# A change to a kernel

A Trainium2 kernel in raw Bass. Each change is traced through the code before it is run; then its result is given, and at the end why.

## The inputs

From the reference program:

~~~python
D_MODEL = 2048
BATCH = 1
SEQ = 512
DEPTH = 1
HEAD_DIM = 64
ATTN_HEADS = 16
ATTN_KV_HEADS = 4
ATTN_GROUP = ATTN_HEADS // ATTN_KV_HEADS
ATTN_WIDTH = ATTN_HEADS * HEAD_DIM
KV_WIDTH = ATTN_KV_HEADS * HEAD_DIM
WINDOW = 128
BLOCK = 128
RWKV_HEADS = 16
RWKV_HEAD_SIZE = 64
RWKV_WIDTH = RWKV_HEADS * RWKV_HEAD_SIZE
DECAY_RANK = 64
ICLR_RANK = 64
VRES_RANK = 32
GATE_RANK = 160
SHIFT_WIDTH = 3 * RWKV_WIDTH + DECAY_RANK + ICLR_RANK + GATE_RANK
FFN_HIDDEN = -(-8 * D_MODEL // (3 * 256)) * 256
IN_SPLITS = (ATTN_WIDTH, KV_WIDTH, KV_WIDTH, SHIFT_WIDTH, D_MODEL, D_MODEL)
N_IN = sum(IN_SPLITS)
NORM_EPS = 1e-5
LNX_EPS = 64e-5
kernel_name = 'hybrid_swa_sink_alibi_rwkv7_gated_swiglu'
_drawn_inputs = setup_inputs
def setup_inputs(seed: int = 0) -> dict:
    key = jax.random.key(seed)
    ks = jax.random.split(key, 32)
    L, D, C = DEPTH, D_MODEL, RWKV_WIDTH
    def nrm(k, shape, scale):
        return jax.random.normal(k, shape, jnp.float32) * scale
    def uni(k, shape, lo, hi):
        return jax.random.uniform(k, shape, jnp.float32, lo, hi)
    return {
        'x': nrm(ks[0], (BATCH, SEQ, D), 1.0),
        'norm_mix': 1.0 + nrm(ks[1], (L, D), 0.02),
        'norm_ffn': 1.0 + nrm(ks[2], (L, D), 0.02),
        'norm_final': 1.0 + nrm(ks[3], (D,), 0.02),
        'w_in': nrm(ks[4], (L, D, N_IN), D ** -0.5),
        'attn_sinks': nrm(ks[5], (L, ATTN_HEADS), 0.5),
        'tshift_mix': uni(ks[6], (L, SHIFT_WIDTH), 0.0, 1.0),
        'decay_up': nrm(ks[7], (L, DECAY_RANK, C), 0.1 * DECAY_RANK ** -0.5),
        'decay_bias': uni(ks[8], (L, C), -5.0, 1.0),
        'iclr_up': nrm(ks[9], (L, ICLR_RANK, C), 0.1 * ICLR_RANK ** -0.5),
        'iclr_bias': nrm(ks[10], (L, C), 0.1),
        'gate_up': nrm(ks[11], (L, GATE_RANK, C), GATE_RANK ** -0.5),
        'k_k': 0.85 + nrm(ks[12], (L, C), 0.05),
        'k_a': 1.0 + nrm(ks[13], (L, C), 0.05),
        'r_k': nrm(ks[14], (L, RWKV_HEADS, RWKV_HEAD_SIZE), 0.1),
        'lnx_w': 1.0 + nrm(ks[15], (L, C), 0.02),
        'lnx_b': nrm(ks[16], (L, C), 0.02),
        'vres_down': nrm(ks[17], (L - 1, D, VRES_RANK), D ** -0.5),
        'vres_mix': uni(ks[18], (L - 1, VRES_RANK), 0.0, 1.0),
        'vres_up': nrm(ks[19], (L - 1, VRES_RANK, C), VRES_RANK ** -0.5),
        'vres_bias': 1.0 + nrm(ks[20], (L - 1, C), 0.1),
        'w_branch_attn': nrm(ks[21], (L, ATTN_WIDTH, D), ATTN_WIDTH ** -0.5),
        'w_branch_rwkv': nrm(ks[22], (L, C, D), C ** -0.5),
        'w_out': nrm(ks[23], (L, D, D), D ** -0.5),
        'ffn_gate': nrm(ks[24], (L, D, FFN_HIDDEN), D ** -0.5),
        'ffn_up': nrm(ks[25], (L, D, FFN_HIDDEN), D ** -0.5),
        'ffn_down': nrm(ks[26], (L, FFN_HIDDEN, D), FFN_HIDDEN ** -0.5),
    }
def setup_inputs(seed=0):
    import zlib
    import numpy as np
    out = dict(_drawn_inputs(seed))
    spreads = {}
    factors = {'norm_mix': 4.288,
     'norm_ffn': 13.488,
     'norm_final': 25.405,
     'attn_sinks': 154.244,
     'decay_up': 22.786,
     'iclr_up': 4.41,
     'iclr_bias': 4.307,
     'k_k': 45.403,
     'k_a': 3.442,
     'lnx_w': 64.0,
     'lnx_b': 64.0}
    for name, (base, spread) in spreads.items():
        noise = np.random.default_rng([zlib.crc32(name.encode()), seed]).standard_normal(out[name].shape)
        drawn = base * np.exp(spread * noise) if base else spread * noise
        out[name] = __import__('jax').numpy.asarray(drawn.astype(out[name].dtype))
    for name, factor in factors.items():
        out[name] = (out[name] * factor).astype(out[name].dtype)
    return out
~~~

## The kernel

This version passes the check below. Parts that the changes do not touch are left out, as marked.

~~~python
import math
from contextlib import ExitStack
import numpy as np
import concourse.bass as bass
from concourse import mybir
P = 128
D_MODEL, T_SEQ = 2048, 512
KD = D_MODEL // P
HEADS, HD = 16, 64
KV_HEADS = 4
GROUP = HEADS // KV_HEADS
WIDTH = HEADS * HD
KV_WIDTH = KV_HEADS * HD
PAIRS = WIDTH // P
BLOCK = 128
OPERAND_ALIGN = 1024
NB = T_SEQ // BLOCK
# ... lines 18 to 25 left out
DECAY_RANK, ICLR_RANK, GATE_RANK = 64, 64, 160
FFN_HIDDEN = -(-8 * D_MODEL // (3 * 256)) * 256
# ... lines 28 to 71 left out
class Arena:
    def __init__(self, nc, at):
        self.nc, self.at = nc, at
    def __call__(self, name, shape, dt=mybir.dt.float32):
        size = int(np.prod(shape)) * (1 if dt == mybir.dt.uint8 else 4)
        t = self.nc.alloc_sbuf_tensor_at(name, [P] + list(shape), dt, offset=self.at)
        self.at += -(-size // 32) * 32
        return t
def build_layer(nc, xT, w_slots, w_ups, w_gu, w_down, norms, pair_cst, low_mu,
                sinks, consts, scan_lq, level_masks, att_cst, out):
    f32, f32r, u8 = mybir.dt.float32, mybir.dt.float32r, mybir.dt.uint8
    ALU, ACT = mybir.AluOpType, mybir.ActivationFunctionType
    AX = mybir.AxisListType.X
    MUL, ADD, SUB = ALU.mult, ALU.add, ALU.subtract
    V, A, PE = nc.vector, nc.scalar, nc.tensor
    gates_dram = nc.dram_tensor("gates_dram", (4 * PAIRS, P, T_SEQ), f32, kind="Internal").ap()
    y_dram = nc.dram_tensor("y_dram", (2 * PAIRS, P, T_SEQ), f32, kind="Internal").ap()
# ... lines 89 to 91 left out
    ident, ones, head_ones, head_mean, head_center = (cst[:, i, :] for i in range(5))
    norm_g = small("norm_g", [3, KD])
    keep = Arena(nc, -(-small.at // OPERAND_ALIGN) * OPERAND_ALIGN)
    raw = [keep(f"raw{s}", [SLOT]) for s in range(2)]
    whi = [keep(f"whi{s}", [SLOT], f32r) for s in range(2)]
    wlo = [keep(f"wlo{s}", [SLOT], f32r) for s in range(2)]
    H_hi = keep("H_hi", [KD, T_SEQ], f32r)
    H_lo = keep("H_lo", [KD, T_SEQ], f32r)
    front = Arena(nc, keep.at)
# ... lines 101 to 107 stand in the diff
    X = start("X", [KD, T_SEQ])
    sq = [start(f"sq{i}", [T_SEQ]) for i in range(5)]
    sqsum = start("sqsum", [T_SEQ])
    qkv = Arena(nc, front.at)
    qT = [qkv(f"qT{g}", [GROUP, T_SEQ]) for g in range(STAGES)]
    vtok = [qkv(f"vtok{g}", [NB, P]) for g in range(STAGES)]
    assert qkv.at <= start.at
    att = Arena(nc, start.at)
    kT = [att(f"kT{g}", [T_SEQ]) for g in range(STAGES)]
    vT = [att(f"vT{g}", [T_SEQ]) for g in range(STAGES)]
    pT = att("pT", [2, 2, T_SEQ])
    yatt = [att(f"yatt{g}", [GROUP, T_SEQ]) for g in range(STAGES)]
    att_const = att("att_const", [2 * BLOCK + HEADS])
    dist = att_const[:, 0:2 * BLOCK]
    slopes = att_const[:, 2 * BLOCK:2 * BLOCK + HEADS]
    sink = att("sink", [HEADS])
# ... lines 124 to 129 stand in the diff
    rw = Arena(nc, front.at)
    scanlq = rw("scanlq", [T_SEQ + 3 * P])
    scan_mask = scanlq[:, 0:T_SEQ]
    lq_mask = scanlq[:, T_SEQ:T_SEQ + 3 * P]
    masks = rw("masks", [P + LEVELS * HALF], u8)
    lq_keep = rw("lq_keep", [3 * P], u8)
    cp_all = rw("cp_all", [PAIRS, NCST])
    cp = [rw(f"cp{i}", [NCST]) for i in range(2)]
    middle, carry = rw("middle", [NB]), rw("carry", [NB])
    kbuf, rbuf, vbuf = (rw(n, [T_SEQ]) for n in ("kbuf", "rbuf", "vbuf"))
    grow, csum, a_in, icl = (rw(n, [T_SEQ]) for n in ("grow", "csum", "a_in", "icl"))
# ... lines 141 to 146 stand in the diff
    Ln = rw("Ln", [2, NB, CHUNK])
    Y = rw("Y", [2, NB, P])
    masks_f32 = Y[:].rearrange("p e t n -> p (e t n)")[:, 0:P + LEVELS * HALF]
    Xc = Lt[:, 0]
    join_x, join_w = (Lt[:, i].rearrange("p t n -> p (t n)")[:, 0:NB * CHUNK] for i in range(2))
# ... lines 152 to 159 stand in the diff
    block_of, place_in = rw("block_of", [P // BASE]), rw("place_in", [BASE])
    column, partial, inverse = (
        a_in[:, i * UNITS * BASE:(i + 1) * UNITS * BASE].rearrange("p (w n) -> p w n", w=UNITS)
        for i in range(3))
    spread = rbuf[:].rearrange("p (w i k) -> p w i k", w=UNITS, i=BASE)
    back = Arena(nc, keep.at)
    M_hi, M_lo = back("M_hi", [KD, T_SEQ], f32r), back("M_lo", [KD, T_SEQ], f32r)
    late = Arena(nc, back.at)
    rstd = late("rstd", [T_SEQ])
# ... lines 169 to 187 left out
    assert max(rw.at, att.at, early.at, late.at, fend.at) <= nc.sbuf_usable_end
    with ExitStack() as ctx:
        def sem(name):
            return ctx.enter_context(nc.semaphore(name))
        dense = [ctx.enter_context(nc.psum_tensor(f"dense{i}", [P, T_SEQ], f32)) for i in range(2)]
        R = [ctx.enter_context(nc.psum_tensor(f"work{i}", [P, T_SEQ], f32)) for i in range(6)]
# ... lines 194 to 203 left out
        rows_loaded = [sem(f"rows_loaded{g}") for g in range(KD // 2)]
        sq_ready, ss_done = sem("sq_ready"), sem("ss_done")
        sq_used = sem("sq_used")
        ms_ready, rms_ready = sem("ms_ready"), sem("rms_ready")
        h_hi_ready, h_lo_ready = sem("h_hi_ready"), sem("h_lo_ready")
        low_ready, shifted = sem("low_ready"), sem("shifted")
        vt_done, vtok_ready = sem("vt_done"), sem("vtok_ready")
        scores_done, stats_ready, exp_done = sem("scores_done"), sem("stats_ready"), sem("exp_done")
        probs_ready, pt_done, pt_read = sem("probs_ready"), sem("pt_done"), sem("pt_read")
# ... lines 213 to 218 stand in the diff
            sem("ksq_ready"), sem("kn_done"), sem("kn_read"), sem("kn_root"))
        prep_ready, bonus_done, bonus_read = sem("prep_ready"), sem("bonus_done"), sem("bonus_read")
        tok_done, tok_read, g_done, g_read = (
            sem("tok_done"), sem("tok_read"), sem("g_done"), sem("g_read"))
        xb_read = sem("xb_read")
        l_read = sem("l_read")
        ln_done, ln_read, lv_done, lv_read = (
            sem("ln_done"), sem("ln_read"), sem("lv_done"), sem("lv_read"))
        x_done, x_read, w1_done, w1_read = (
# ... lines 228 to 241 left out
        yb_hi, attn_lo, rwkv_lo, rows_free = sem("yb_hi"), sem("attn_lo"), sem("rwkv_lo"), sem("rows_free")
# ... lines 243 to 269 left out
        def by_block(ap):
            return ap.rearrange("p (t n) -> p t n", t=NB)
# ... lines 272 to 276 left out
        def second_halves(ap, level):
            dims = "p t" if len(ap.shape) == 3 else "p"
            split = ap.rearrange(f"{dims} (g two n) -> {dims} g two n", two=2, n=2 << level)
            return split[:, :, :, 1, :] if len(ap.shape) == 3 else split[:, :, 1, :]
        def wide(ap, n):
            return ap.unsqueeze(1).to_broadcast([P, n, ap.shape[-1]])
# ... lines 283 to 294 left out
        def _(sp):
# ... lines 296 to 303 left out
            for g in range(KD // 2):
                sp.dma_start(X[:, 2 * g:2 * g + 2, :],
                             xT[2 * g:2 * g + 2].rearrange("k p t -> p k t")).then_inc(rows_loaded[g], 16)
# ... lines 307 to 311 left out
            sp.dma_start(cst[:], consts).then_inc(cst_loaded, 16)
            load(index(0, 2, 2))
            sp.dma_start(lowmu[:], low_mu).then_inc(att_loaded, 16)
            sp.dma_start(att_const[:], att_cst).then_inc(att_loaded, 16)
            sp.dma_start(sink[:], sinks).then_inc(att_loaded, 16)
            for n in range(3, RW0 + 2):
                load(index(0, 2, n))
            sp.wait_ge(pv_read, STAGES * NB)
            sp.wait_ge(yatt_stored, 16 * STAGES)
# ... lines 321 to 330 stand in the diff
                        sp.wait_ge(y_fin, p)
                        sp.dma_start(y_dram[p + PAIRS - 1], bonus[:]).then_inc(y_stored, 16)
# ... lines 333 to 339 stand in the diff
                end = min(2 * h + 2, KD - 1)
                sp.dma_start(ystage[:, 2 * h:end, :], y_dram[2 * h:end].rearrange("k p t -> p k t")
                             ).then_inc(rows_loaded[h], 16)
            for s in range(2):
                sp.wait_ge(gate_stored[s], 16 * (2 * PAIRS + 1))
            for m in range(2):
                sp.dma_start(gin[m][:], gates_dram[2 * m:2 * m + 2].rearrange("k p t -> p k t")
                             ).then_inc(gin_loaded[m], 16)
            with sp.Fori(1, KD // 2) as i:
# ... lines 349 to 400 left out
        def _(pool):
            def low_part(ix, cols=SLOT):
# ... lines 403 to 405 left out
                for i in range(LOW_PIECES):
                    at = slice(i * piece, (i + 1) * piece)
                    done = nc.gpsimd.tensor_tensor(wlo[s][:, at], raw[s][:, at],
                                                   whi[s][:, at].bitcast(f32), SUB)
# ... lines 410 to 418 left out
            for k in range(SPLIT_ROW, KD - 1):
                pool.wait_ge(yb_hi, k + 1)
                nc.gpsimd.tensor_tensor(H_lo[:, k, :], ystage[:, k, :], H_hi[:, k, :].bitcast(f32), SUB
# ... lines 422 to 440 left out
        def _(act):
# ... lines 442 to 448 left out
            def copy(dst, src, scale=1.0):
                return A.activation(dst, src, ACT.Copy, scale=scale)
            def split(ix, cols=SLOT):
# ... lines 452 to 455 left out
                copy(whi[s][:, 0:cols], raw[s][:, 0:cols]).then_inc(hi_ready, 1)
            act.wait_ge(warm, 1)
            copy(tmp1[:, 0:1], proj[:, 0:1])
            act.wait_ge(norms_loaded, 16)
            def hi_part(k):
                act.wait_ge(rows_loaded[k // 2], 16)
                copy(H_hi[:, k, :], X[:, k, :], norm_g[:, 0, k:k + 1]).then_inc(h_hi_ready, 1)
            def square(k):
                if k >= 5:
                    act.wait_ge(sq_used, k - 4)
                A.activation(sq[k % 5][:], X[:, k, :], ACT.Square).then_inc(sq_ready, 1)
            def first_split(s, q):
# ... lines 468 to 470 left out
                copy(whi[s][:, at], raw[s][:, at]).then_inc(first_hi if q < 3 else hi_ready, 1)
# ... lines 472 to 483 left out
            copy(kT[0][:], dense[0][:]).then_inc(evacuated, 1)
# ... lines 485 to 488 left out
            copy(vT[0][:], dense[1][:]).then_inc(evacuated, 1)
            act.wait_ge(ms_ready, 1)
            A.activation(rstd1[:], rstd1[:], ACT.Sqrt).then_inc(rms_ready, 1)
            for n in range(2, ATT_TILES):
                split(index(0, 2, n + 2))
            for g in range(STAGES):
# ... lines 495 to 498 left out
                def exps(d, e):
                    W = 2 * (g * NB + d) + e
                    act.wait_ge(stats_ready, W + 1)
                    for h in range(GROUP):
                        p_h = probs[W % 4][:, h, first_key(d):2 * BLOCK]
                        A.activation(p_h, p_h, ACT.Exp,
                                     bias=negmax[W % 4][:, h:h + 1],
                                     accum_out=rowsum[W % 4][:, h:h + 1])
                    A.activation(sinkexp[W % 4][:], sinkexp[W % 4][:], ACT.Exp).then_inc(exp_done, 1)
                def turned(d, e):
                    act.wait_ge(pt_done, 2 * (g * NB + d) + e + 5)
                    if d:
                        copy(pT[:, e, 0, :], R[5][:])
                    copy(pT[:, e, 1, :], R[0][:]).then_inc(pt_read, 1)
                act.wait_ge(vt_done, g + 1)
                copy(vtok[g][:], by_block(R[0][:])).then_inc(vtok_ready, 1)
# ... lines 515 to 517 left out
                for d in range(NB):
# ... lines 519 to 524 left out
                        for e in range(2):
                            exps(d + 1, e)
                    fill("probs1")
                    act.wait_ge(pv_done, D + 1)
                    copy(yatt[g][:, :, d * BLOCK:(d + 1) * BLOCK],
                         R[5][:].rearrange("p (h t) -> p h t", h=GROUP)).then_inc(pv_read, 1)
                    fill("out")
                act.wait_ge(pv_read, (g + 1) * NB)
                act.dma_start(y_dram[g * GROUP:(g + 1) * GROUP].rearrange("k p t -> p k t"),
                              yatt[g][:]).then_inc(yatt_stored, 16)
# ... lines 535 to 541 stand in the diff
                    p = i * 2 + u
                    c = cp[u]
                    def front_tile(j):
                        split(index(i, 2 * RW_TILES, RW0 + u * RW_TILES + j + 2))
                    def gate_step(tile, k):
                        if k < KD - 1:
                            return
                        n, s, _ = index(i, 2 * RW_TILES, RW0 + u * RW_TILES + 3 + tile)
                        if n == MERGE0 - 1:
                            act.wait_ge(tile_done, MERGE0)
                            for row in range(PAIRS, SPLIT_ROW):
                                act.wait_ge(rows_loaded[row // 2], 32)
                                copy(H_hi[:, row, :], ystage[:, row, :]).then_inc(yb_hi, 1)
                        split(index(i, 2 * RW_TILES, RW0 + u * RW_TILES + 3 + tile + 2))
                        act.wait_ge(evacuated, n + 3)
                        A.activation(gout[tile % 2][:], gout[tile % 2][:], ACT.Sigmoid
                                     ).then_inc(gate_ready, 1)
                        act.wait_ge(gate_ready, p * 4 + tile + 1)
                        act.dma_start(gates_dram[p * 4 + tile], gout[tile % 2][:]
                                      ).then_inc(gate_stored[tile % 2], 16)
                    fill = Fill(gate_step)
                    front_tile(0)
                    act.wait_ge(cp_ready, p + 1)
                    act.wait_ge(ups_done, p + 3)
                    A.activation(grow[:], R[0][:], ACT.Sigmoid, bias=c[:, C_DB:C_DB + 1]
                                 ).then_inc(up_read, 1)
# ... lines 568 to 573 stand in the diff
                    A.activation(grow[:], csum[:], ACT.Exp, scale=LAMBDA).then_inc(exps_ready, 1)
                    A.activation(carry[:, 0:NB - 1], carry[:, 0:NB - 1], ACT.Exp, scale=-LAMBDA)
                    front_tile(1)
                    act.wait_ge(kn_read, p + 1)
                    A.activation(tmp1[:], tmp1[:], ACT.Sqrt).then_inc(kn_root, 1)
                    front_tile(2)
                    fill("prep")
                    for bank, dst, count in ((R[1], btok, 1), (R[2], ktok, 2), (R[0], vtk, 3)):
                        act.wait_ge(tok_done, p * 3 + count)
                        copy(dst[:], by_block(bank[:])).then_inc(tok_read, 1)
                    fill("tok")
                    for w in range(2 * NB):
                        act.wait_ge(g_done, p * (2 * NB) + w + 1)
                        copy(Lt[:, w % 2, w // 2, :], g_bank(w)[:, 0:P]).then_inc(l_read, 1)
                    fill("gram")
                    fill("solve")
                    for e in range(2):
                        act.wait_ge(ln_done, p * 2 + e + 1)
                        for c in heads:
                            copy(Ln[c, e], by_block(RL[e][c, :])[:, :, c])
# ... lines 594 to 600 stand in the diff
                        copy(W1[:], R_half(RW)).then_inc(w1_read, 1)
                        act.wait_ge(x_done, p * SOLVE_LEVELS + level + 1)
                        for e in range(2):
                            done = copy(Xc[heads[e], :, heads[0]], of_head(RX[0], e))
                        done.then_inc(x_read, 1)
                        fill("level_a")
                        fill("level_b")
                    act.wait_ge(join_w_done, p + 1)
                    copy(join_w, R[4][:, 0:NB * CHUNK]).then_inc(join_w_read, 1)
                    act.wait_ge(join_x_done, p + 1)
                    for e in range(2):
                        done = copy(join_x[heads[e]], R[3][0:CHUNK, e * NB * CHUNK:(e + 1) * NB * CHUNK])
# ... lines 613 to 615 left out
                    for t in range(NB):
                        if t + 1 < NB:
                            act.wait_ge(s_ready, p * NB + t + 1)
                            copy(SA[:], S[:], carry[:, t:t + 1]).then_inc(sa_ready, 1)
                        act.wait_ge(m2_done, p * NB + t + 1)
                        copy(utok[:, t, :], R[3][:, 0:P]).then_inc(u_ready, 1)
                        if t:
                            fill("u")
                            fill("state")
                        fill("rhs")
                    fill("u")
                    fill("state")
                    act.wait_ge(y_done, p + 1)
                    copy(kkbuf[:], R[5][:])
                    A.activation(tmp1[:], R[5][:], ACT.Square).then_inc(y_read, 1)
                    if p == PAIRS - 1:
# ... lines 632 to 638 stand in the diff
            for k in range(SPLIT_ROW, KD - 1):
                act.wait_ge(rows_loaded[k // 2], 32)
                copy(H_hi[:, k, :], ystage[:, k, :]).then_inc(yb_hi, 1)
            act.wait_ge(y_fin, PAIRS)
            copy(H_hi[:, KD - 1, :], bonus[:]).then_inc(yb_hi, 1)
            with act.Fori(0, KD // 2) as i:
                for u in range(2):
                    m = i * 2 + u
                    split(index(i, 2, MERGE0 + u + 2))
                    act.wait_ge(mrg_ready, m + 1)
                    copy(tile_of(M_hi, m), mrg[u][:]).then_inc(m_hi_ready, 1)
            with act.Fori(0, KD // 2) as i:
                for u in range(2):
# ... lines 652 to 656 left out
                    A.activation(sqx[:], x2[u][:], ACT.Square).then_inc(x2sq_ready, 1)
                    copy(tile_of(H_hi, m), x2[u][:], norm_g[:, 1, bass.ds(m, 1)]).then_inc(x2_hi, 1)
            act.wait_ge(ms2_ready, 1)
            A.activation(rstd[:], rstd[:], ACT.Sqrt).then_inc(rms2_ready, 1)
            def hidden(g, t, cols):
                for u in range(2):
                    if u == 1:
                        hn = g * FG + t
                        act.wait_ge(gate_n_ready, hn + 1)
                        A.activation(gate_s[:], gate_n[:], ACT.Silu).then_inc(silu_ready, 1)
                    split(ffn_index(g, t, u + 2), cols)
                    if u == 1:
                        act.wait_ge(hid_ready, hn + 1)
                        copy(tile_of(G_hi, t), hid[:]).then_inc(g_hi_ready, 1)
            def last_square(m):
                act.wait_ge(fin_ready, m + 1)
                act.wait_ge(acc_ready, m + KD + 1)
                A.activation(fsq[:], tile_of(resid, m), ACT.Square).then_inc(fsq_ready, 1)
# ... lines 675 to 691 left out
            for m in range(POOL_OUT):
                done = copy(resid[:, m, :], resid[:, m, :], norm_g[:, 2, m:m + 1])
            done.then_inc(weighted, 1)
            for h in range(2):
                act.wait_ge(tail_fin, h + 1)
                A.activation(tail_sq[:, time_half[h]], resid[:, KD - 1, time_half[h]], ACT.Square
                             ).then_inc(tail_squared, 1)
                act.wait_ge(tail_mean, h + 1)
                A.activation(tail_ms[h], tail_ms[h], ACT.Sqrt).then_inc(tail_root, 1)
                act.wait_ge(tail_spread, h + 1)
                copy(tail_scale[:, time_half[h]], R[1][:, time_half[h]]).then_inc(scale_copied, 1)
        @block.vector
        def _(dve):
# ... lines 705 to 709 left out
            V.memset(proj[:, 0:1], 0.0).then_inc(warm, 1)
            dve.wait_ge(norms_loaded, 16)
            V.memset(sqsum[:], 0.0)
            def first_low(s, q):
# ... lines 714 to 718 left out
                V.tensor_tensor(wlo[s][:, at], raw[s][:, at], whi[s][:, at].bitcast(f32), SUB
# ... lines 720 to 724 left out
            for q in range(4):
                first_low(0, q)
                for k in range(4 * q, 4 * q + 4):
                    dve.wait_ge(h_hi_ready, k + 1)
                    V.scalar_tensor_tensor(H_lo[:, k, :], X[:, k, :], norm_g[:, 0, k:k + 1],
                                           H_hi[:, k, :].bitcast(f32), MUL, SUB).then_inc(h_lo_ready, 1)
# ... lines 731 to 737 left out
            V.tensor_tensor(wlo[0][:], raw[0][:], whi[0][:].bitcast(f32), SUB).then_inc(lo_ready, 1)
# ... lines 739 to 741 left out
            V.tensor_scalar(rstd1[:], R[0][:], 1.0 / D_MODEL, NORM_EPS, MUL, ADD).then_inc(ms_ready, 1)
# ... lines 743 to 761 left out
            def shift(dst, mu, scratch=tmp1):
                fence()
                cur, prev = proj[:, 1:T_SEQ + 1], proj[:, 0:T_SEQ]
                V.tensor_tensor(scratch[:], prev, cur, SUB)
# ... lines 766 to 770 left out
            for g in range(STAGES):
                def next_tile(tile, k):
# ... lines 773 to 776 left out
                    else:
                        evacuate(proj[:, 1:T_SEQ + 1], LOW0 + tile, tile % 2)
                        shift(low[tile][:], lowmu[:, tile:tile + 1])
                fill = Fill(next_tile, ATT_FILL[g])
                def stats(d, e):
# ... lines 782 to 801 left out
                    V.tensor_tensor(sinkexp[s][:], sinks_e, rowmax[s][:], SUB).then_inc(stats_ready, 1)
# ... lines 803 to 827 left out
            def block_constants():
# ... lines 829 to 837 left out
                                    .rearrange("p (g n) -> p g n", n=2 << level), ADD)
                fence()
                V.tensor_tensor(same_block[:], upper[:], ident, ADD)
                V.tensor_reduce(place_in[:], ident.rearrange("p (b i) -> p i b", i=BASE), AX, ADD)
                fence()
                V.tensor_reduce(block_of[:], same_block[:].rearrange("p (b i) -> p b i", i=BASE), AX, ALU.max)
                fence()
                V.tensor_copy(same_block[:].rearrange("p (b i) -> p b i", i=BASE),
                              block_of[:].unsqueeze(2).to_broadcast([P, P // BASE, BASE]))
# ... lines 847 to 852 stand in the diff
            for i in range(PAIRS // 2):
                for u in range(2):
                    p = i * 2 + u
                    n0 = i * (2 * RW_TILES) + RW0 + u * RW_TILES
                    c = cp[u]
                    col = lambda k: c[:, k:k + 1]
                    s0 = (RW0 + u * RW_TILES) % 2
                    def gate_step(tile, k):
                        if k < KD - 1:
# ... lines 862 to 868 left out
                    evacuate(proj[:, 1:T_SEQ + 1], n0, s0)
                    shift(kbuf[:], col(C_MUK))
                    fence()
                    V.tensor_scalar(kkbuf[:], kbuf[:], col(C_KK), None, MUL)
# ... lines 873 to 875 left out
                    V.tensor_tensor_scan(csum[:], scan_mask, grow[:], 0.0, MUL, ADD)
                    fence()
                    at_middle = by_block(csum[:])[:, :, CHUNK - 1:CHUNK]
                    V.tensor_copy(middle[:].unsqueeze(2), at_middle)
                    fence()
                    V.tensor_tensor(by_block(csum[:]), by_block(csum[:]),
                                    middle[:].unsqueeze(2).to_broadcast([P, NB, P]), SUB)
                    fence()
                    V.tensor_tensor(carry[:, 0:NB - 1].unsqueeze(2),
                                    by_block(csum[:])[:, 0:NB - 1, P - 1:P],
                                    middle[:, 1:NB].unsqueeze(2), ADD)
                    V.tensor_tensor(zn, by_block(csum[:]), by_block(grow[:]), SUB).then_inc(cum_ready, 1)
                    V.tensor_scalar(tmp2[:], icl[:], 1.0, col(C_KA), SUB, MUL)
                    fence()
                    V.scalar_tensor_tensor(kbuf[:], tmp2[:], 1.0, kbuf[:], ADD, MUL)
                    fence()
                    dve.wait_ge(exps_ready, p + 1)
                    V.tensor_tensor(kap[:], kbuf[:], grow[:], MUL)
                    evacuate(proj[:, 1:T_SEQ + 1], n0 + 1, 1 - s0)
                    shift(rbuf[:], col(C_MUR), csum)
# ... lines 896 to 898 left out
                    V.tensor_tensor(q, by_block(rbuf[:]), by_block(a_in[:]), MUL)
                    V.scalar_tensor_tensor(tmp2[:], rbuf[:], col(C_RK), kbuf[:], MUL, MUL)
# ... lines 901 to 905 left out
                    V.tensor_tensor(zn, zn, by_block(kkbuf[:]), MUL)
                    V.scalar_tensor_tensor(tmp1[:], icl[:], -1.0, kkbuf[:], MUL, MUL)
                    fence()
                    V.tensor_tensor(icl[:], tmp1[:], grow[:], MUL).then_inc(prep_ready, 1)
                    evacuate(proj[:, 1:T_SEQ + 1], n0 + 2, s0)
                    shift(vbuf[:], col(C_MUV))
# ... lines 912 to 914 left out
                    V.tensor_tensor(bonus[:], vbuf[:], R[3][:], MUL).then_inc(bonus_read, 1)
# ... lines 916 to 965 left out
                    for at_level, level in enumerate(range(BASE_LEVELS, LEVELS)):
# ... lines 967 to 970 left out
                        fill("level_a")
                        for e in range(2):
                            dve.wait_ge(p2_done, p * (2 * SOLVE_LEVELS) + 2 * at_level + e + 1)
                            dve.sem_inc(p2_seen, 1)
                            mask = masks[:, P + level * HALF:P + (level + 1) * HALF]
                            V.copy_predicated(
                                second_halves(Y[:, e], level),
                                wide(mask, NB).rearrange("p t (g n) -> p t g n", n=2 << level),
                                R_half(RP[e]).rearrange("p t (g n) -> p t g n", n=2 << level)
# ... lines 980 to 985 stand in the diff
                        done = V.tensor_copy(Y[heads[0], e, :, heads[1]], R_half(RP[e])[heads[0]])
                    done.then_inc(join_read, 1)
                    fill("join_b")
                    for t in range(NB):
                        dve.wait_ge(m1_done, p * NB + t + 1)
                        if t == 0:
                            dve.wait_ge(lv_read, p + 1)
                        V.tensor_tensor(rhs[:, t, :], lv[:, t, :], R[2][:, 0:P], ADD
                                        ).then_inc(rhs_ready, 1)
# ... lines 995 to 997 left out
                        fill("rhs")
                        if t + 1 < NB:
                            dve.wait_ge(m3_done, p * (NB - 1) + t + 1)
                            dve.wait_ge(sa_ready, p * (NB - 1) + t + 1)
                            for e in range(2):
                                d = slice(e * HD, e * HD + HD)
                                last = V.scalar_tensor_tensor(S[d, d], R[4][d, d], carry[d, t:t + 1],
                                                              SA[d, d], MUL, ADD)
                            last.then_inc(s_ready, 1)
# ... lines 1007 to 1013 stand in the diff
                    def rwkv_low(k, row):
                        dve.wait_ge(yb_hi, k + 1)
                        V.tensor_tensor(H_lo[:, k, :], row, H_hi[:, k, :].bitcast(f32), SUB
                                        ).then_inc(rwkv_lo, 1)
                    dve.wait_ge(var_done, p + 1)
                    V.tensor_scalar(tmp2[:], R[1][:], LNX_EPS, None, ADD).then_inc(var_read, 1)
                    if p == PAIRS - 1:
                        for k in range(PAIRS, SPLIT_ROW):
                            rwkv_low(k, ystage[:, k, :])
# ... lines 1023 to 1034 left out
            with dve.Fori(0, KD // 2) as i:
                for u in range(2):
# ... lines 1037 to 1046 left out
                    V.tensor_tensor(tile_of(M_lo, m), mrg[u][:], tile_of(M_hi, m).bitcast(f32), SUB
                                    ).then_inc(m_lo_ready, 1)
            V.memset(sqacc[:], 0.0)
            with dve.Fori(0, KD // 2) as i:
                for u in range(2):
# ... lines 1052 to 1061 left out
                    V.scalar_tensor_tensor(tile_of(H_lo, m), x2[u][:], norm_g[:, 1, bass.ds(m, 1)],
                                           tile_of(H_hi, m).bitcast(f32), MUL, SUB
                                           ).then_inc(x2_lo, 1)
            dve.wait_ge(ss2_done, 1)
            V.tensor_scalar(rstd[:], R[2][:], 1.0 / D_MODEL, NORM_EPS, MUL, ADD).then_inc(ms2_ready, 1)
# ... lines 1067 to 1069 left out
            def hidden_tiles(g):
                with dve.Fori(0, FG) as t:
# ... lines 1072 to 1082 left out
                    V.tensor_tensor(tile_of(G_lo, t), hid[:], tile_of(G_hi, t).bitcast(f32), SUB
# ... lines 1084 to 1112 left out
            def tail_average(h):
                dve.wait_ge(tail_ss, h + 1)
                V.tensor_scalar(tail_ms[h], R[2 + h][:, 0:2], 1.0 / D_MODEL, NORM_EPS, MUL, ADD
# ... lines 1116 to 1137 left out
        def _(pe):
            pe.sem_inc(pt_done, 4)
            pe.sem_inc(ups_done, 2)
            def steps(s, bank, ks, first, last, hi=H_hi, lo=H_lo, w0=0):
# ... lines 1142 to 1236 left out
            for i in range(PAIRS // 2):
                for u in range(2):
# ... lines 1239 to 1247 left out
                        if k == KD - 1:
                            done.then_inc(tile_done, 1)
                        if p == PAIRS - 1 and tile == 3 and k == PAIRS - 1:
                            done.then_inc(rows_free, 1)
                    fill = Fill(gate_step)
                    front_tile(tile_ix(0))
                    pe.wait_ge(low_ready, 1)
                    pe.wait_ge(pv_read, STAGES * NB)
                    pe.wait_ge(ups_loaded[u], i * 16 + 16)
# ... lines 1257 to 1264 stand in the diff
                    front_tile(tile_ix(1))
                    pe.wait_ge(ksq_ready, p + 1)
                    PE.matmul(R[3][:], head_ones, tmp1[:], start=True, stop=True).then_inc(kn_done, 1)
                    front_tile(tile_ix(2))
                    fill("prep")
                    pe.wait_ge(prep_ready, p + 1)
                    PE.matmul(R[3][:], head_ones, tmp2[:], start=True, stop=True).then_inc(bonus_done, 1)
                    for bank, src in ((R[1], icl), (R[2], kap), (R[0], vbuf)):
                        if src is vbuf:
                            pe.wait_ge(shifted, p * 3 + N_LOW + 3)
                        for t in range(NB):
                            at = slice(t * P, (t + 1) * P)
                            if src is vbuf:
# ... lines 1278 to 1285 left out
                    for t in range(NB):
# ... lines 1287 to 1291 left out
                        for src, half in ((icl, 0), (kap, 2 * P)):
                            for e in range(2):
# ... lines 1294 to 1297 left out
                                if src is kap:
# ... lines 1299 to 1313 left out
                    PE.matmul(R[5][:], same_block[:], rbuf[:], start=True, stop=True
# ... lines 1315 to 1377 left out
                    for t in range(NB):
# ... lines 1379 to 1390 left out
                        if t + 1 == NB:
                            for tt in range(NB):
# ... lines 1393 to 1397 left out
                                if tt < t:
                                    for e in range(2):
                                        PE.matmul(R[5][heads[e], cols], utok[:, tt, heads[e]],
# ... lines 1401 to 1403 left out
                        if t + 1 < NB:
                            PE.matmul(R[4][:, 0:P], btok[:, t, :], utok[:, t, :],
# ... lines 1406 to 1408 left out
                        if t + 1 == NB:
                            for e in range(2):
                                done = PE.matmul(R[5][heads[e], t * P:(t + 1) * P], utok[:, t, heads[e]],
# ... lines 1412 to 1429 left out
            def high_first(n, u):
                s, bank = (MERGE0 + u) % 2, halves[u][0]
                pe.wait_ge(hi_ready, n + 1)
                for k in range(PAIRS):
                    wk = slice(k * P, (k + 1) * P)
                    PE.matmul(bank[:], whi[s][:, wk], H_hi[:, k, :], start=(k == 0), stop=False)
                    PE.matmul(bank[:], whi[s][:, wk], H_lo[:, k, :], start=False, stop=False)
                pe.wait_ge(lo_ready, n + 1)
                for k in range(PAIRS):
                    wk = slice(k * P, (k + 1) * P)
                    done = PE.matmul(bank[:], wlo[s][:, wk], H_hi[:, k, :], start=False,
# ... lines 1441 to 1455 left out
            def later_tile(ix, ks=KD, hi=H_hi, lo=H_lo):
# ... lines 1457 to 1460 left out
            def tile_as_ready(ix, ready, count, depth=KD, hi=H_hi, lo=H_lo):
# ... lines 1462 to 1534 left out
def _tiles(w):
    k, n = w.shape
    return np.ascontiguousarray(w.reshape(k // P, P, n // P, P).transpose(2, 1, 0, 3)).reshape(n // P, P, k)
def _shape_constants():
    i = np.arange(P)
    eye = np.eye(P, dtype=np.float32)
    head = (i[:, None] // HD == i[None, :] // HD).astype(np.float32)
    consts = np.stack([eye, np.ones((P, P), np.float32), head, head / HD, eye - head / HD], 1)
    s, t = i[:, None], i[None, :]
    same = s // CHUNK == t // CHUNK
    lq_mask = np.stack([same & (t >= s), same & (t > s), same & (t >= s)], 1).astype(np.float32)
    scan = np.broadcast_to((np.arange(T_SEQ) % CHUNK != 0).astype(np.float32), (P, T_SEQ))
    scan_lq = np.concatenate([scan, lq_mask.reshape(P, 3 * P)], 1)
# ... lines 1548 to 1552 left out
    levels = np.concatenate(levels, 1).astype(np.float32)
    q, k = np.arange(BLOCK)[:, None], np.arange(2 * BLOCK)[None, :]
    d = BLOCK + q - k
    valid = (d >= 0) & (d < BLOCK)
    masked = np.float32(-1e30)
    dist = np.where(valid, -d, masked)
    slopes = np.broadcast_to(2.0 ** (-8.0 * np.arange(1, HEADS + 1) / HEADS), (P, HEADS))
    att = np.concatenate([dist, slopes], 1).astype(np.float32)
    return consts, np.ascontiguousarray(scan_lq), levels, np.ascontiguousarray(att)
def kernel(**inputs):
    import concourse.bacc as _bacc
    from concourse.bass_utils import run_bass_kernel_spmd as _run
    a = {k: np.asarray(v) for k, v in inputs.items()}
    w_in = a["w_in"][0]
    at = np.cumsum([0, WIDTH, KV_WIDTH, KV_WIDTH, WIDTH, WIDTH, WIDTH, DECAY_RANK, ICLR_RANK,
                    GATE_RANK, D_MODEL, D_MODEL])
    wq, wk, wv, wr, wrk, wrv, wdw, wda, wdg, wga, wgb = (
        w_in[:, at[j]:at[j + 1]] for j in range(11))
    order = []
    for gp in range(KV_HEADS // 2):
        order += [wk[:, gp * P:(gp + 1) * P], wv[:, gp * P:(gp + 1) * P]]
        for h in range(GROUP):
# ... lines 1575 to 1588 stand in the diff
    w_branch = _tiles(np.concatenate([wba.reshape(WIDTH, D_MODEL), a["w_branch_rwkv"][0]], 0))
    w_slots = np.concatenate([w_front, w_branch, _tiles(a["w_out"][0])], 0)
    gt, ut = _tiles(a["ffn_gate"][0]), _tiles(a["ffn_up"][0])
    w_gu = np.ascontiguousarray(np.stack([gt, ut], 1)).reshape(2 * gt.shape[0], P, SLOT)
    down = a["ffn_down"][0].reshape(GROUPS_F, DSLOT, D_MODEL)
    w_down = np.concatenate([_tiles(down[g]) for g in range(GROUPS_F)], 0)
    norms = np.ascontiguousarray(np.stack(
        [a["norm_mix"][0], a["norm_ffn"][0], a["norm_final"]], 0).reshape(3, KD, P).transpose(2, 0, 1))
    mu = a["tshift_mix"][0]
    mu_r, mu_k, mu_v, mu_low = mu[:WIDTH], mu[WIDTH:2 * WIDTH], mu[2 * WIDTH:3 * WIDTH], mu[3 * WIDTH:]
# ... lines 1599 to 1605 stand in the diff
    arrays = {
        "xT": np.ascontiguousarray(a["x"][0].T).reshape(KD, P, T_SEQ), "w_slots": w_slots,
        "w_ups": w_ups, "w_gu": w_gu, "w_down": w_down,
        "norms": norms, "pair_cst": pair_cst, "low_mu": low_mu, "sinks": sinks, "consts": consts,
        "scan_lq": scan_lq, "level_masks": levels, "att_cst": att_cst}
    nc = _bacc.Bacc("TRN2", target_bir_lowering=False, num_devices=1)
    args = {n: nc.dram_tensor(n, v.shape, mybir.dt.from_np(v.dtype), kind="ExternalInput").ap()
            for n, v in arrays.items()}
    out = nc.dram_tensor("out", (KD, P, T_SEQ), mybir.dt.float32, kind="ExternalOutput").ap()
    build_layer(nc, out=out, **args)
    r = _run(nc, [arrays], core_ids=[0])
    return np.ascontiguousarray(r.results[0]["out"].reshape(D_MODEL, T_SEQ).T)[None]
~~~

## The check

Each version is built for the chip and then run in the instruction-level simulator with its race detector on. The run must end, and the outputs must be finite and agree with the reference within bounds. A version can fail by a data race, a semaphore race, a deadlock, NaN or inf, wrong values, a read of memory that it has not written, or a refusal by the build. The simulator fills memory that was never written with NaN and refuses most reads of bytes that still belong to an earlier tile.

## Change 1, to the kernel above

~~~diff
--- before.py
+++ after.py
@@ -101,7 +101,7 @@
     tmp1 = front("tmp1", [T_SEQ])
     rstd1 = front("rstd1", [T_SEQ])
     ups = [front(f"ups{i}", [3, P]) for i in range(2)]
-    low = [front(f"low{i}", [T_SEQ]) for i in range(3)]
+    low0 = front("low0", [T_SEQ])
     proj = front("proj", [T_SEQ + 1])
     lowmu = front("lowmu", [3])
     start = Arena(nc, front.at)
@@ -124,6 +124,7 @@
     rowmax, negmax, rowsum, sinkexp, rowinv = (
         [att(f"{n}{i}", [GROUP]) for i in range(4)]
         for n in ("rowmax", "negmax", "rowsum", "sinkexp", "rowinv"))
+    low = [low0] + [att(f"low{i}", [T_SEQ]) for i in (1, 2)]
     att_x = Arena(nc, qkv.at)
     probs = [att_x(f"probs{i}", [GROUP, 2 * BLOCK]) for i in range(4)]
     assert att_x.at <= start.at
@@ -141,6 +142,8 @@
     kkbuf, kap, tmp2, gbuf, bonus = (
         rw(n, [T_SEQ]) for n in ("kkbuf", "kap", "tmp2", "gbuf", "bonus"))
     scratch_end = rw.at
+    gate_hi, gate_lo, gate_rest = (rw(n, [T_SEQ], f32r) for n in ("gate_hi", "gate_lo", "gate_rest"))
+    up_hi, up_lo = rw("up_hi", [2, P], f32r), rw("up_lo", [P], f32r)
     zq = rw("zq", [NB, 2, P])
     lq = rw("lq", [2, NB, 3, P])
     Lt = rw("Lt", [2, NB, P])
@@ -152,8 +155,9 @@
     W1 = rw("W1", [NB, HALF])
     Lcross = rw("Lcross", [2, NB, CHUNK])
     btok, ktok, vtk = (rw(n, [NB, P]) for n in ("btok", "ktok", "vtk"))
-    lv, rhs, utok = (rw(n, [NB, P]) for n in ("lv", "rhs", "utok"))
-    att_rows = (kbuf, rbuf, vbuf, grow, csum, a_in, icl, kap)
+    rhs, utok = (rw(n, [NB, P]) for n in ("rhs", "utok"))
+    lv = kap[:].rearrange("p (t n) -> p t n", t=NB)
+    att_rows = (kbuf[:], rbuf[:], vbuf[:], grow[:], csum[:], a_in[:], icl[:], proj[:, 1:T_SEQ + 1])
     S, SA = rw("S", [P]), rw("SA", [P])
     gout = [rw(f"gout{i}", [T_SEQ]) for i in range(2)]
     upper, same_block = rw("upper", [P]), rw("same_block", [P])
@@ -213,6 +217,7 @@
         pv_done, pv_read = sem("pv_done"), sem("pv_read")
         yatt_stored = sem("yatt_stored")
         ups_loaded = [sem(f"ups_loaded{s}") for s in range(2)]
+        low_high, up_high, up_split = sem("low_high"), sem("up_high"), sem("up_split")
         cp_ready, ups_done, up_read = sem("cp_ready"), sem("ups_done"), sem("up_read")
         cum_ready, exps_ready = sem("cum_ready"), sem("exps_ready")
         ksq_ready, kn_done, kn_read, kn_root = (
@@ -321,10 +326,11 @@
             sp.dma_start(scanlq[:], scan_lq).then_inc(rw_loaded, 16)
             sp.dma_start(masks_f32, level_masks).then_inc(rw_loaded, 16)
             sp.dma_start(cp_all[:], pair_cst).then_inc(rw_loaded, 16)
+            sp.dma_start(ups[0][:], w_ups[0]).then_inc(ups_loaded[0], 16)
             for p in range(PAIRS):
-                u = p % 2
-                sp.wait_ge(ups_done, p + 1)
-                sp.dma_start(ups[u][:], w_ups[p]).then_inc(ups_loaded[u], 16)
+                if p + 1 < PAIRS:
+                    sp.wait_ge(ups_done, p + 2)
+                    sp.dma_start(ups[(p + 1) % 2][:], w_ups[p + 1]).then_inc(ups_loaded[(p + 1) % 2], 16)
                 for j in range(RW_TILES):
                     load(index(0, 2 * RW_TILES, RW0 + 2 + p * RW_TILES + j))
                     if j == 0 and p:
@@ -333,7 +339,7 @@
                     if j == 4 and p == PAIRS - 1:
                         sp.wait_ge(base_ready, PAIRS)
                         for k in range(PAIRS):
-                            sp.dma_start(att_rows[k][:], y_dram[k]).then_inc(rows_loaded[k // 2], 16)
+                            sp.dma_start(att_rows[k], y_dram[k]).then_inc(rows_loaded[k // 2], 16)
             sp.wait_ge(y_stored, 16 * PAIRS)
             sp.wait_ge(y_done, PAIRS)
             for h in range(PAIRS // 2, PAIRS):
@@ -535,7 +541,14 @@
             act.wait_ge(shifted, N_LOW)
             A.activation(low[0][0:DECAY_RANK, :], low[0][0:DECAY_RANK, :], ACT.Tanh)
             A.activation(low[1][:], low[1][:], ACT.Sigmoid)
-            A.activation(low[2][:], low[2][:], ACT.Sigmoid).then_inc(low_ready, 1)
+            A.activation(low[2][:], low[2][:], ACT.Sigmoid).then_inc(low_high, 1)
+            act.wait_ge(low_high, 1)
+            copy(gate_hi[:], low[1][:])
+            copy(gate_rest[:], low[2][:]).then_inc(low_high, 1)
+            def up_part(p):
+                act.wait_ge(ups_loaded[p % 2], p // 2 * 16 + 16)
+                copy(up_hi[:], ups[p % 2][:, 1:3, :]).then_inc(up_high, 1)
+            up_part(0)
             act.wait_ge(rw_loaded, 48)
             for i in range(PAIRS // 2):
                 for u in range(2):
@@ -568,6 +581,8 @@
                     A.activation(icl[:], R[1][:], ACT.Sigmoid, bias=c[:, C_IB:C_IB + 1]
                                  ).then_inc(up_read, 1)
                     copy(gbuf[:], R[2][:]).then_inc(up_read, 1)
+                    if p + 1 < PAIRS:
+                        up_part(p + 1)
                     act.wait_ge(cum_ready, p + 1)
                     A.activation(a_in[:], csum[:], ACT.Exp, scale=-LAMBDA)
                     A.activation(zq[:, :, 0, :], zq[:, :, 0, :], ACT.Exp, scale=-LAMBDA)
@@ -594,7 +609,7 @@
                         copy(Lcross[heads[1], e], by_block(RL[e][heads[1], :])[:, :, heads[0]]
                              ).then_inc(ln_read, 1)
                     act.wait_ge(lv_done, p + 1)
-                    copy(lv[:], by_block(R[1][:])).then_inc(lv_read, 1)
+                    copy(lv, by_block(R[1][:])).then_inc(lv_read, 1)
                     fill("base")
                     for level in range(SOLVE_LEVELS):
                         act.wait_ge(w1_done, p * SOLVE_LEVELS + level + 1)
@@ -632,7 +647,7 @@
                         act.wait_ge(rows_free, 1)
                         for k in range(PAIRS):
                             act.wait_ge(rows_loaded[k // 2], 48)
-                            copy(H_hi[:, k, :], att_rows[k][:]).then_inc(yb_hi, 1)
+                            copy(H_hi[:, k, :], att_rows[k]).then_inc(yb_hi, 1)
                     fill("y")
                     act.wait_ge(var_read, p + 2)
                     A.activation(tmp2[:], tmp2[:], ACT.Sqrt).then_inc(var_root, 1)
@@ -847,6 +862,16 @@
                 fence()
             dve.wait_ge(pv_read, STAGES * NB)
             V.memset(lq[:], 0.0)
+            dve.wait_ge(low_high, 2)
+            V.tensor_tensor(gate_lo[:], low[1][:], gate_hi[:].bitcast(f32), SUB)
+            V.tensor_tensor(gate_rest[32:64, :], low[2][32:64, :], gate_rest[32:64, :].bitcast(f32), SUB
+                            ).then_inc(low_ready, 1)
+            def up_low(p):
+                dve.wait_ge(up_high, p + 1)
+                V.tensor_tensor(up_lo[:], ups[p % 2][:, 1, :], up_hi[:, 0, :].bitcast(f32), SUB)
+                V.tensor_tensor(up_hi[64:96, 1, :], ups[p % 2][64:96, 2, :], up_hi[64:96, 1, :].bitcast(f32),
+                                SUB).then_inc(up_split, 1)
+            up_low(0)
             dve.wait_ge(rw_loaded, 48)
             V.memset(by_block(scan_mask)[:, :, CHUNK:CHUNK + 1], 1.0)
             fence()
@@ -980,6 +1005,8 @@
                             ).then_inc(p2_read, 1)
                         fill("level_b")
                     V.memset(S[:], 0.0).then_inc(s_ready, 1)
+                    if p + 1 < PAIRS:
+                        up_low(p + 1)
                     fill("join_a")
                     dve.wait_ge(join_done, p + 1)
                     for e in range(2):
@@ -1007,7 +1034,7 @@
                     if p == PAIRS - 1:
                         for k in range(PAIRS):
                             dve.wait_ge(yb_hi, k + 1)
-                            V.tensor_tensor(H_lo[:, k, :], att_rows[k][:], H_hi[:, k, :].bitcast(f32), SUB
+                            V.tensor_tensor(H_lo[:, k, :], att_rows[k], H_hi[:, k, :].bitcast(f32), SUB
                                             ).then_inc(attn_lo, 1)
                     for place in ("u", "state", "y"):
                         fill(place)
@@ -1257,8 +1284,11 @@
                     pe.wait_ge(y_read, p + 1)
                     pe.wait_ge(var_read, p + 1)
                     up = ups[u]
-                    PE.matmul(R[2][:], up[:, 1, :], low[1][:], start=True, stop=False)
-                    PE.matmul(R[2][:], up[:, 2, :], low[2][:], start=False, stop=True)
+                    pe.wait_ge(up_split, p + 1)
+                    PE.matmul(R[2][:], up_hi[:, 0, :], gate_hi[:], start=True, stop=False)
+                    PE.matmul(R[2][:], up_hi[:, 0, :], gate_lo[:], start=False, stop=False)
+                    PE.matmul(R[2][:], up_lo[:], gate_hi[:], start=False, stop=False)
+                    PE.matmul(R[2][:], up_hi[:, 1, :], gate_rest[:], start=False, stop=True)
                     PE.matmul(R[0][:], up[0:64, 0, :], low[0][0:64, :], start=True, stop=True)
                     PE.matmul(R[1][:], up[64:128, 0, :], low[0][64:128, :], start=True, stop=True
                               ).then_inc(ups_done, 1)
@@ -1575,14 +1605,16 @@
             for e in range(2):
                 head = (2 * gp + e) * GROUP + h
                 order.append(wq[:, head * HD:(head + 1) * HD])
-    order += [wdw, wda, wdg, np.zeros((D_MODEL, 2 * P - GATE_RANK), np.float32)]
+    rest = wdg[:, P:]
+    order += [wdw, wda, wdg, rest, rest, np.zeros((D_MODEL, P - 96), np.float32)]
     for p in range(PAIRS):
         c = slice(p * P, (p + 1) * P)
         order += [wrk[:, c], wr[:, c], wrv[:, c]]
         for m in (2 * p, 2 * p + 1):
             order += [wga[:, m * P:(m + 1) * P], wgb[:, m * P:(m + 1) * P]]
     w_front = _tiles(np.concatenate(order, 1))
-    gate_up = np.concatenate([a["gate_up"][0], np.zeros((2 * P - GATE_RANK, WIDTH), np.float32)], 0)
+    g_up = a["gate_up"][0]
+    gate_up = np.concatenate([g_up, g_up[P:], g_up[P:], np.zeros((P - 96, WIDTH), np.float32)], 0)
     ups = np.concatenate([a["decay_up"][0], a["iclr_up"][0], gate_up], 0)
     w_ups = np.ascontiguousarray(ups.reshape(3, P, PAIRS, P).transpose(2, 1, 0, 3))
     wba = a["w_branch_attn"][0].reshape(KV_HEADS // 2, 2, GROUP, HD, D_MODEL).transpose(0, 2, 1, 3, 4)
@@ -1599,7 +1631,8 @@
     pair_cst = np.stack([mu_k, mu_r, mu_v, a["decay_bias"][0], a["iclr_bias"][0], a["k_k"][0],
                          a["k_a"][0], a["r_k"][0].reshape(WIDTH), a["lnx_w"][0], a["lnx_b"][0]], 0)
     pair_cst = np.ascontiguousarray(pair_cst.reshape(NCST, PAIRS, P).transpose(2, 1, 0))
-    low_mu = np.concatenate([mu_low, np.zeros(3 * P - mu_low.shape[0], np.float32)])
+    mu_rest = mu_low[2 * P:]
+    low_mu = np.concatenate([mu_low, mu_rest, mu_rest, np.zeros(P - 96, np.float32)])
     low_mu = np.ascontiguousarray(low_mu.reshape(3, P).T)
     sinks = np.ascontiguousarray(np.broadcast_to(a["attn_sinks"][0], (P, HEADS)))
     consts, scan_lq, levels, att_cst = _shape_constants()
~~~

### Trace

1. Hunks in order.
- `low1`, `low2` leave `front` and go to the end of `att`; `low0` stays.
- `rw` gains `gate_hi`, `gate_lo`, `gate_rest` (2048 B each), `up_hi` (1024 B) and `up_lo` (512 B) after `scratch_end`.
- `lv` becomes a view of `kap`; `att_rows[7]` changes from `kap` to `proj[:, 1:]`.
- New semaphores: `low_high`, `up_high`, `up_split`.
- SP loads `ups` one pair ahead.
- ACT makes hi parts, DVE lo parts, and PE replaces two fp32 matmuls into `R[2]` with four f32r ones.
- Host packing repeats the last 32 gate ranks three times.

2. Space and offsets. `front` shrinks by 4096 B. Relative to the new `front.at`, `start` takes 32768+10240+2048 = 45056. With STAGES = 2 (the host orders `KV_HEADS // 2` groups), `att` runs: kT 45056, vT 49152, pT 53248, yatt 61440, att_const 77824, sink 78912, small statistics to 79616, low1 79616, low2 81664, end 83712. The absolute `att` end is unchanged: -4096+4096.

3. `rw`, taking CHUNK = HALF = 64, LEVELS = 5, NCST = 10 (these lines are left out): `scratch_end` = 29504, gates to 35648, up_hi to 36672, up_lo to 37184, zq to 41280, lq to 53568, Lt to 57664, Ln to 59712, Y to 63808, W1 to 64832, Lcross to 66880, btok/ktok/vtk to 73024, rhs/utok to 77120, S/SA to 78144, gout to 82240, upper/same_block to 83264, then about 96 B: 83360. That is below the `att` end of 83712, which already passed the assert. `rw` itself grew 7680-2048-4096 = 1536 B absolute. The space check closes on these inferred sizes.

4. Does `low2` (81664–83712) collide with `gout[1]`, `upper`, `same_block`, and `low1` with `gout`? The low tiles are last read by ACT's copies, which raise `low_high` to 2, and by DVE's two subtractions after `dve.wait_ge(low_high, 2)`. `gout` is first filled in a pair's gate steps, later in DVE's program. The call of `block_constants()` is left out. In the passing layout `upper` lay at 76608, inside yatt[1] (69632–77824), so a call before `rw_loaded` would have overwritten rows awaiting `yatt_stored`. The new DVE reads stand before `dve.wait_ge(rw_loaded, 48)`. A call after that wait and the `fence()` behind it is also after them, so the collision closes.

5. Can ACT's first writes of `gate_hi` hit live attention data? `probs` spans 20480–36864, so the gates and `up_hi` lie on it. ACT has already passed `act.wait_ge(pv_read, (g + 1) * NB)`, whose copies waited on `pv_done` for every block; PE needed the probabilities' transposes for those. PE matmuls finish in program order by the Trainium skill (TensorE), so all probs reads are over. `up_lo` at 36672–37184 is written by DVE after `dve.wait_ge(pv_read, STAGES * NB)`.

6. The low path. ACT sigmoids `low[2]` with `low_high` 1, waits for 1, then copies; the FIFO queue puts the tanh and the `low[1]` sigmoid earlier. The second increment makes 2. DVE writes `gate_lo` and rows 32–63 of `gate_rest`, and increments `low_ready`. PE's `pe.wait_ge(low_ready, 1)` covers `low[0]` too, because DVE waited on ACT. Operands start at partition 32 with 32 rows and both SBUF inputs share a quadrant: legal.

7. `ups` loads. Before the loop `ups[0]` gets pair 0. Trip p=0 waits `ups_done` ≥ 2, already given by `pe.sem_inc(ups_done, 2)`, and fills `ups[1]`. Trip p=1 waits 3, so pair 0's matmuls are done, and refills `ups[0]`. Trip p=6 waits 8 and loads pair 7; p=7 loads nothing. The old contents are also read by ACT and DVE, but PE's `up_split` wait stands after both and before `ups_done`. ACT's threshold is 16 for p=0,1, 32 for p=2,3, up to 64 for p=6,7. Two loads on one `ups_loaded` cannot both be in flight, since the next waits through PE for the first.

8. Can `up_part(p+1)` overwrite `up_hi` while PE reads it? ACT in pair p passed `act.wait_ge(ups_done, p + 3)`, which is the last up-projection matmul of pair p. For p=0 that is 3 = 2+1. DVE's `up_low(p+1)` waits `up_high` ≥ p+2, issued after that, so `up_lo` is free too. PE in pair p+1 waits `up_split` ≥ p+2, and that increment is on DVE's second subtraction; its queue is FIFO and neither subtraction reads the other's output. No overwrite.

9. Does the early load deadlock? In pair p, ACT reaches `up_part(p+1)` after `front_tile(0)`, which splits the tile that SP loads at j=0 of trip p. SP issues `ups[p+1]` before that tile, and its wait `ups_done` ≥ p+2 concerns pair p-1. For pair 0, `ups[0]` needs only `pv_read` and `yatt_stored`, issued by ACT earlier. DVE's `up_low(p+1)` comes near the joins, while the ACT copy sits in the preparation phase. No cycle appears.

10. `lv` on `kap`. ACT writes it after `lv_done`. PE reads `kap` in the token transposes and the gram matmuls `((icl, 0), (kap, 2 * P))`, all earlier in its program; the exact `lv` matmul lines are left out, but ACT takes `lv` after all 2·NB gram results (`g_done`). DVE then reads `lv` in the `rhs` loop, gated by `lv_read`, and writes `kap` only in the next pair, behind several `fence()` calls. In the last pair the attention row that would have destroyed `lv` goes to `proj`.

11. Is `proj` free for that DMA? It follows `base_ready` ≥ PAIRS; pair 7's three evacuations into `proj` and the shift of `vbuf` precede the base solve in DVE's program. Later gate steps use `gout`. ACT waits 48 on `rows_loaded`: 16 from X and 2×16 here. A view of 512 columns from byte 4 is fp32 aligned. `M_hi` reuses these bytes only after `y_fin`, when the H copies are made.

12. `ystage` sits in an arena whose start is left out. If it starts at `scratch_end`, rows 8–14 cover 45888–60224, now part of lq, Lt, Ln and Y instead of Lt onward. The load waits `y_done` ≥ PAIRS, after the last matmul on those buffers.

13. Values. Host columns: 64+64+160+32+32+32 = 384; up rows 160+32+32+32 = 256; `low_mu` 288+96 = 384. In `gate_rest` the bands are hi, lo, hi; in `up_hi[:, 1]` they are hi, hi, lo. The fourth matmul therefore gives hi·hi+lo·hi+hi·lo for the last 32 ranks. Rows 96–127 hold sigmoid(0)=0.5 against zero weights. The first three matmuls give the same sum for 128 ranks, start only on the first, one bank. Only lo·lo is dropped. All operands are f32r tiles written by ACT or DVE.

14. Forecast: a pass is expected. The riskiest access is ACT's refill of `up_hi` during a pair, closed by `act.wait_ge(ups_done, p + 3)`; next is `low2` under `same_block`, closed by the `low_high` wait before `rw_loaded` and the `fence()` after it. Remaining doubt lies in unseen lines: arena constants and the `block_constants` call.

Verdict before the run: it passes the check (chance of passing: 87 in 100).

### Result

The version passed the check.

## Why change 1 passed

A near version failed with a data race:

~~~text
RaceCondition: Single-core race (core 0)
READ(low1_106) without proper synchronization with prior op WRITE(low1_106) which is Activation instruction #181, but this READ is only synchronized with Activation instructions through #177.
Prior Instruction I-1115 : ACT Activation out=[dt.float32@low1_106_set:[[512, 128], [1, 512]]] in=[dt.float32@low1_106_set:[[512, 128], [1, 512]], 0, 1, 0] func=ActivationFunctionType.Sigmoid 
Current Instruction I-1117 : ACT Activation out=[dt.float32r@gate_hi_132_set:[[512, 128], [1, 512]]] in=[dt.float32@low1_106_set:[[512, 128], [1, 512]], 0, 1, 0] func=ActivationFunctionType.Copy 
~~~

From that version to this one:

~~~diff
--- before.py
+++ after.py
@@ -327,8 +327,9 @@
             sp.dma_start(masks_f32, level_masks).then_inc(rw_loaded, 16)
             sp.dma_start(cp_all[:], pair_cst).then_inc(rw_loaded, 16)
+            sp.dma_start(ups[0][:], w_ups[0]).then_inc(ups_loaded[0], 16)
             for p in range(PAIRS):
-                u = p % 2
-                sp.wait_ge(ups_done, p + 1)
-                sp.dma_start(ups[u][:], w_ups[p]).then_inc(ups_loaded[u], 16)
+                if p + 1 < PAIRS:
+                    sp.wait_ge(ups_done, p + 2)
+                    sp.dma_start(ups[(p + 1) % 2][:], w_ups[p + 1]).then_inc(ups_loaded[(p + 1) % 2], 16)
                 for j in range(RW_TILES):
                     load(index(0, 2 * RW_TILES, RW0 + 2 + p * RW_TILES + j))
@@ -541,5 +542,6 @@
             A.activation(low[0][0:DECAY_RANK, :], low[0][0:DECAY_RANK, :], ACT.Tanh)
             A.activation(low[1][:], low[1][:], ACT.Sigmoid)
-            A.activation(low[2][:], low[2][:], ACT.Sigmoid)
+            A.activation(low[2][:], low[2][:], ACT.Sigmoid).then_inc(low_high, 1)
+            act.wait_ge(low_high, 1)
             copy(gate_hi[:], low[1][:])
             copy(gate_rest[:], low[2][:]).then_inc(low_high, 1)
@@ -861,5 +863,5 @@
             dve.wait_ge(pv_read, STAGES * NB)
             V.memset(lq[:], 0.0)
-            dve.wait_ge(low_high, 1)
+            dve.wait_ge(low_high, 2)
             V.tensor_tensor(gate_lo[:], low[1][:], gate_hi[:].bitcast(f32), SUB)
             V.tensor_tensor(gate_rest[32:64, :], low[2][32:64, :], gate_rest[32:64, :].bitcast(f32), SUB
~~~

The easiest place to break was ACT reading its own output. `A.activation(low[1][:], low[1][:], ACT.Sigmoid)` writes `low1`, and two instructions later `copy(gate_hi[:], low[1][:])` reads it on the same engine. The near version had no wait between them, only the `low[2]` sigmoid. The SP lines of the diff change only the `ups` loads, which the message does not name. Its message names exactly this pair, I-1115 and I-1117, and says the read is synchronized with Activation instructions only through #177, while the write is #181.

The rule behind the message: on ACT, a later place in the queue does not make an earlier write visible; a wait on a completed increment or an explicit drain is needed between them. The Trainium skill (VectorE: DVE Perf Modes) likewise measures stale same-engine reads without a semaphore, one of them a ScalarE accumulator output read as the next operation's `scale`.

Here the `low[2]` sigmoid carries `.then_inc(low_high, 1)` and `act.wait_ge(low_high, 1)` precedes both copies. ScalarE is strict FIFO, so the increment also covers the earlier `low[1]` sigmoid. The copy of `low[2]` into `gate_rest` needed the same wait.

That first increment makes a DVE wait for 1 too early, so DVE waits for 2, which only the second copy supplies. Whether the near version gives stale values on a chip was not run. In the printed lines of the kernel before the change no ACT instruction reads what these sigmoids wrote.

The trace in hindsight. The forecast was right. Step 6 decided it: it follows `low_high` to 1 at the sigmoid, through ACT's wait, to 2 at the second copy and on to DVE. It did not say what would fail without ACT's wait. Step 3's sizes use left-out constants, step 4 infers where `block_constants` is called, step 10 lacks the `lv` matmul lines, step 11 takes the later gate steps unseen, and step 12 assumes the start of `ystage`. The pass settles for the simulator the space and overlay doubts behind these, with no race reported; it settles nothing about the chip.

To carry over. When a change adds an ACT instruction that reads what an earlier ACT instruction wrote, look for a wait on a completed increment or an explicit drain between them, and recount the thresholds of other engines that wait on the same semaphore.
